# A change to a kernel

A Trainium2 kernel in Tile. Each change is traced through the code before it is run; then its result is given, and at the end why.

## The inputs

From the reference program:

~~~python
D_MODEL = 1024
BATCH = 1
SEQ = 1024
DEPTH = 1
DEC_BATCH = 1
DEC_SEQ = 64
PAST_LEN = 512
CHUNK = 64
Q_BLOCK = 128
EPS = 1e-6
MLA_HEADS = 4
Q_LORA = 384
KV_LORA = 256
QK_NOPE = 128
QK_ROPE = 64
QK_DIM = QK_NOPE + QK_ROPE
V_DIM = 128
ROPE_THETA = 10000.0
MLA_WIDTH = MLA_HEADS * V_DIM
GLA_HEADS = 4
GLA_DK = 64
GLA_DV = 128
GLA_GATE_RANK = 16
GLA_TAU = 16.0
GLA_WIDTH = GLA_HEADS * GLA_DV
MIX_WIDTH = MLA_WIDTH + GLA_WIDTH
IN_SPLITS = (Q_LORA, KV_LORA, QK_ROPE, GLA_HEADS * GLA_DK, GLA_HEADS * GLA_DK, GLA_WIDTH, GLA_GATE_RANK, GLA_WIDTH)
IN_COLS = Q_LORA + KV_LORA + QK_ROPE + 2 * GLA_HEADS * GLA_DK + GLA_WIDTH + GLA_GATE_RANK + GLA_WIDTH
D_FF = 4 * D_MODEL
kernel_name = 'hymba_mla_gla_adaln_stream_step'
_drawn_inputs = setup_inputs
def setup_inputs(seed: int = 0) -> dict:
    key = jax.random.key(seed)
    ks = jax.random.split(key, 28)
    def nrm(k, shape, s):
        return jax.random.normal(k, shape, jnp.float32) * s
    def gain(k, shape):
        return 1.0 + 0.02 * jax.random.normal(k, shape, jnp.float32)
    return {
        'x_prompt': nrm(ks[0], (BATCH, SEQ, D_MODEL), 1.0),
        'x_sample': nrm(ks[1], (DEC_BATCH, DEC_SEQ, D_MODEL), 1.0),
        'cache_mla_latent': nrm(ks[2], (DEPTH, DEC_BATCH, PAST_LEN, KV_LORA), 1.0),
        'cache_mla_krope': nrm(ks[3], (DEPTH, DEC_BATCH, PAST_LEN, QK_ROPE), 1.0),
        'state_gla': nrm(ks[4], (DEPTH, DEC_BATCH, GLA_HEADS, GLA_DK, GLA_DV), 1.0),
        'c_prompt': nrm(ks[5], (BATCH, D_MODEL), 1.0),
        'c_sample': nrm(ks[6], (DEC_BATCH, D_MODEL), 1.0),
        'w_ada': nrm(ks[7], (DEPTH, D_MODEL, 6 * D_MODEL), D_MODEL ** -0.5),
        'b_ada': nrm(ks[8], (DEPTH, 6 * D_MODEL), 0.02),
        'g_norm1': gain(ks[9], (DEPTH, D_MODEL)),
        'w_in': nrm(ks[10], (DEPTH, D_MODEL, IN_COLS), D_MODEL ** -0.5),
        'g_q_lora': gain(ks[11], (DEPTH, Q_LORA)),
        'w_uq': nrm(ks[12], (DEPTH, Q_LORA, MLA_HEADS * QK_DIM), Q_LORA ** -0.5),
        'g_kv_lora': gain(ks[13], (DEPTH, KV_LORA)),
        'w_ukv': nrm(ks[14], (DEPTH, KV_LORA, MLA_HEADS * (QK_NOPE + V_DIM)), KV_LORA ** -0.5),
        'g_q_head': gain(ks[15], (DEPTH, QK_DIM)),
        'g_k_head': gain(ks[16], (DEPTH, QK_DIM)),
        'w_gate_up': nrm(ks[17], (DEPTH, GLA_GATE_RANK, GLA_HEADS * GLA_DK), GLA_GATE_RANK ** -0.5),
        'b_gate_up': nrm(ks[18], (DEPTH, GLA_HEADS * GLA_DK), 0.1),
        'g_gla_out': gain(ks[19], (DEPTH, GLA_WIDTH)),
        'w_out': nrm(ks[20], (DEPTH, MIX_WIDTH, D_MODEL), MIX_WIDTH ** -0.5),
        'g_norm2': gain(ks[21], (DEPTH, D_MODEL)),
        'w_up': nrm(ks[22], (DEPTH, D_MODEL, D_FF), D_MODEL ** -0.5),
        'w_down': nrm(ks[23], (DEPTH, D_FF, D_MODEL), D_FF ** -0.5),
    }
def setup_inputs(seed=0):
    import zlib
    import numpy as np
    out = dict(_drawn_inputs(seed))
    spreads = {}
    factors = {'cache_mla_krope': 4.311,
     'g_norm1': 3.115,
     'g_q_lora': 24.199,
     'g_kv_lora': 7.148,
     'g_q_head': 25.071,
     'g_k_head': 23.158,
     'g_gla_out': 22.333,
     'g_norm2': 10.261}
    for name, (base, spread) in spreads.items():
        noise = np.random.default_rng([zlib.crc32(name.encode()), seed]).standard_normal(out[name].shape)
        drawn = base * np.exp(spread * noise) if base else spread * noise
        out[name] = __import__('jax').numpy.asarray(drawn.astype(out[name].dtype))
    for name, factor in factors.items():
        out[name] = (out[name] * factor).astype(out[name].dtype)
    return out
~~~

## The kernel

This version passes the check below. Parts that the changes do not touch are left out, as marked.

~~~python
from contextlib import ExitStack
import numpy as np
import concourse.bass as bass
import concourse.tile as tile
from concourse import mybir
from concourse.masks import make_identity
from concourse._compat import with_exitstack
F32 = mybir.dt.float32
F32R = mybir.dt.float32r
I32 = mybir.dt.int32
AF = mybir.ActivationFunctionType
ALU = mybir.AluOpType
AX = mybir.AxisListType
PSUM = bass.MemoryType.PSUM
DRAM = bass.MemoryType.DRAM
P = 128
D = 1024
KT = D // P
SEQ = 1024
DEC = 64
PAST = 512
TOK = SEQ + DEC
H = 4
FF = 4096
EPS = 1e-6
NEG = -3.0e38
TILES = [(i * P, P) for i in range(8)] + [(SEQ, DEC)]
HT = TOK // 2
CHUNKS = [(0, 384), (384, 384), (768, 320)]
SCALE = 192 ** -0.5
def f32(ap):
    return ap.bitcast(F32)
# ... lines 33 to 35 left out
def interleave(gens, rest=()):
    t = 0.0
    streams = [g if isinstance(g, Stream) else Stream(g) for g in gens]
    for s in streams:
        s.ready = 0.0
    while any(s not in rest for s in streams):
        able = [s for s in streams if s.cond is None or s.cond()]
        assert able, "streams wait for each other"
        ready = [s for s in able if s.ready <= t]
        if not ready:
            t = min(s.ready for s in able)
            continue
        s = ready[0]
        try:
            pe, wait, s.cond = next(s.gen)
            t += pe
            s.ready = t + wait
        except StopIteration:
            s.cond = None
            streams.remove(s)
@with_exitstack
def layer(ctx: ExitStack, tc: tile.TileContext, I, O):
    nc = tc.nc
    ACT, DVE, POOL, PE, SP = nc.scalar, nc.vector, nc.gpsimd, nc.tensor, nc.sync
    const = ctx.enter_context(tc.tile_pool(reuse_waits="tile", name="const", bufs=1))
    dram = ctx.enter_context(tc.tile_pool(name="dram", bufs=1, space=DRAM))
    psA = ctx.enter_context(tc.tile_pool(name="psA", bufs=4, space=PSUM))
    psT = ctx.enter_context(tc.tile_pool(name="psT", bufs=2, space=PSUM))
    psG = ctx.enter_context(tc.tile_pool(name="psG", bufs=2, space=PSUM))
    def mm_bank():
        return psA.tile([P, 512], F32, name="mm")
    def tp_bank():
        return psT.tile([P, 512], F32, name="tp")
    def g_bank():
        return psG.tile([P, 512], F32, name="g")
    def mm3(out, ah, al, bh, bl, first, last):
        PE.matmul(out, lhsT=ah, rhs=bh, start=first, stop=False)
        PE.matmul(out, lhsT=ah, rhs=bl, start=False, stop=False)
# ... lines 74 to 79 stand in the diff
                       ("g_q_lora", 3), ("g_kv_lora", 2), ("g_gla_out", 4)):
        ACT.dma_start(vs[row:row + rows], I[name].rearrange("a (r p) -> (a r) p", p=P))
        row += rows
    ACT.dma_start(vs[89:90], I["g_q_head"][:, 0:P])
    ACT.dma_start(vs[90:91], I["g_k_head"][:, 0:P])
    ident = const.tile([P, P], F32, name="ident")
    make_identity(nc, ident)
    mhalf = const.tile([P, 4], F32, name="mhalf")
    POOL.memset(mhalf, -0.5)
    scT = const.tile([P, KT, 32], F32, name="scT")
    POOL.memset(scT, 0.0)
    ones = const.tile([P, P], F32, name="ones")
    POOL.memset(ones, 1.0)
    def rstd(out, ss, n, w, inv, eps=EPS):
        POOL.tensor_scalar(out=out, in0=ss, scalar1=inv, scalar2=eps, op0=ALU.mult, op1=ALU.add)
        POOL.tensor_tensor(out=out, in0=out, in1=mhalf[:n, :w], op=ALU.pow)
    vT = const.tile([P, 91], F32, name="vT")
    pv = tp_bank()
    PE.transpose(pv[:, 0:91], vs, ident[:91, :91])
    DVE.tensor_copy(vT, pv[:, 0:91])
    cT, g1T, g2T, bT = vT[:, 0:16], vT[:, 16:24], vT[:, 24:32], vT[:, 32:80]
    gqlT, gkvT, gglT, gqhT, gkhT = vT[:, 80:83], vT[:, 83:85], vT[:, 85:89], vT[:, 89:90], vT[:, 90:91]
    ACT.activation(scT[:, :, 0:2], cT.rearrange("p (s k) -> p k s", s=2), AF.Silu)
    tc.keep_in_program_order(ACT.preload_act_table_set("natural_log_exp_and_others"))
    modT = const.tile([P, 6, KT, 2], F32, name="modT")
    G12 = const.tile([P, 2, KT, 2], F32, name="G12")
    kraw = const.tile([P, 13, 64], F32, name="kraw")
    mscq = const.tile([P, 9], F32, name="mscq")
    cq_d = dram.tile([P, 3, TOK], F32, name="cq_d")
    lat_d = dram.tile([P, 2, TOK], F32, name="lat_d")
# ... lines 110 to 117 stand in the diff
            was[k] = wpool.tile([P, D], F32, name=tag)
            SP.dma_start(was[k], I["w_ada"][k * P:(k + 1) * P, m * D:(m + 1) * D])
        for k in range(ahead):
            load(k)
        acc = None
        for k in range(KT):
            yield 0, 3500, None
            if acc is None:
                acc = bank()
            for j in range(4):
                PE.matmul(acc[32 * j:32 * j + 32, 0:256], lhsT=scT[:, k, :], rhs=was[k][:, 256 * j:256 * (j + 1)],
                          start=(k == 0), stop=(k == KT - 1), tile_position=(0, 32 * j))
            if k + ahead < KT:
                load(k + ahead)
# ... lines 132 to 140 stand in the diff
            PE.transpose(tp[:, hf * P:(hf + 1) * P], ms[:, hf * P:(hf + 1) * P], ident)
        src = tp[:, 0:256].rearrange("p (h j r) -> p j h r", h=2, r=32)[:, :, :, 0:2]
        bia = bT[:, 8 * m:8 * m + 8].rearrange("p (j h s) -> p j h s", h=2, s=1).broadcast_to([P, 4, 2, 2])
        DVE.tensor_tensor(out=modT[:, m].rearrange("p (j h) s -> p j h s", h=2), in0=src, in1=bia, op=ALU.add)
        if m in (1, 4):
            i, gT = (0, g1T) if m == 1 else (1, g2T)
            DVE.tensor_scalar(out=G12[:, i], in0=modT[:, m], scalar1=1.0, scalar2=None, op0=ALU.add)
            DVE.tensor_tensor(out=G12[:, i], in0=G12[:, i],
                              in1=gT.rearrange("p (k s) -> p k s", s=1).broadcast_to([P, KT, 2]), op=ALU.mult)
        yield 300, 0, None
    def normed_T(xt, xn, n, sm, put):
        st = sm.tile([P, 2], F32, name="st")
        ACT.activation(xn[:n], xt[:n], AF.Square, accum_out=st[:n, 0:1])
        rstd(st[:n, 1:2], st[:n, 0:1], n, 1, 1.0 / D)
        DVE.tensor_scalar(out=xn[:n], in0=xt[:n], scalar1=st[:n, 1:2], scalar2=None, op0=ALU.mult)
        yield 0, 3500, None
        for half in range(2):
            tp = tp_bank()
            for k in range(4):
                kt = 4 * half + k
                PE.transpose(tp[:, k * P:k * P + n], xn[:n, kt * P:(kt + 1) * P], ident[:n, :n])
            put(half, heads(tp)[:, :, :n])
            yield 450, 0, None
    wctx = ctx.enter_context(ExitStack())
    wp = wctx.enter_context(tc.tile_pool(reuse_waits="tile", name="wp", bufs=2, side="right"))
    rawp = wctx.enter_context(tc.tile_pool(reuse_waits="tile", name="rawp", bufs=3, side="right"))
    groups = {}
    def load_group(key, src, nk, n, step=2, after=None):
        if after is not None:
            yield 0, 0, after
        wh = wp.tile([P, nk, n], F32R, name="wh")
        wl = wp.tile([P, nk, n], F32R, name="wl")
        units = [(k, min(step, nk - k)) for k in range(0, nk, step)]
        raws = {}
        def load(u):
            k, kn = units[u]
            raws[u] = rawp.tile([P, kn, n], F32, name="raw")
            SP.dma_start(raws[u], src[k * P:(k + kn) * P].rearrange("(k p) n -> p k n", p=P))
        for u in range(min(3, len(units))):
            load(u)
        yield 0, 4000, None
        for u, (k, kn) in enumerate(units):
            ACT.copy(wh[:, k:k + kn], raws[u])
            DVE.tensor_tensor(out=wl[:, k:k + kn], in0=raws[u], in1=f32(wh[:, k:k + kn]), op=ALU.subtract)
            if u + 3 < len(units):
                load(u + 3)
            yield 0, 1500, None
        groups[key] = (wh, wl)
    done = set()
    def has(*keys):
        return lambda: all(k in done or k in groups for k in keys)
    hctx = ctx.enter_context(ExitStack())
    hpool = hctx.enter_context(tc.tile_pool(reuse_waits="tile", name="hpool", bufs=1, side="right"))
    hh = hpool.tile([P, KT, TOK], F32R, name="hh")
    hl = hpool.tile([P, KT, TOK], F32R, name="hl")
    with ExitStack() as dctx:
        wap = dctx.enter_context(tc.tile_pool(reuse_waits="tile", name="wap", bufs=5))
        xq = dctx.enter_context(tc.tile_pool(reuse_waits="tile", name="xq", bufs=2))
        sm = dctx.enter_context(tc.tile_pool(reuse_waits="tile", name="sm", bufs=3))
        hf = xq.tile([P, KT, TOK], F32, name="hf", bufs=1)
        def x_tiles():
            for i, (off, n) in enumerate(TILES):
                xt = xq.tile([P, D], F32, name="xt", bufs=3)
                SP.dma_start(xt[:n], I["x_sample"] if i == 8 else I["x_prompt"][off:off + n])
                xn = xq.tile([P, D], F32, name="xn")
                def put(half, src):
                    eng = ACT.copy if half else DVE.tensor_copy
                    eng(hf[:, 4 * half:4 * half + 4, off:off + n], src)
# ... lines 209 to 213 left out
        for (c0, cn) in CHUNKS:
            for kt in range(KT):
# ... lines 216 to 219 left out
                cs = slice(c0, c0 + cn)
# ... lines 221 to 224 left out
    def attn_pool(name, bufs):
        return actx.enter_context(tc.tile_pool(reuse_waits="tile", name=name, bufs=bufs))
# ... lines 227 to 229 left out
    with ExitStack() as gctx:
        big = gctx.enter_context(tc.tile_pool(reuse_waits="tile", name="big", bufs=1))
        gw = gctx.enter_context(tc.tile_pool(reuse_waits="tile", name="gw", bufs=2))
        sm = gctx.enter_context(tc.tile_pool(reuse_waits="tile", name="smg", bufs=2))
# ... lines 234 to 260 left out
        def loader():
            for j, (key, a, b) in enumerate(GROUPS):
                after = None if j < 2 else has("end " + GROUPS[j - 2][0])
                yield from load_group(key, w_in_cols(a, b), 8, b - a, after=after)
                if j in (1, 3, 5, 6):
                    yield from mod_vec({1: 2, 3: 3, 5: 4, 6: 5}[j], rawp, "raw", dp, mm_bank, 3)
            yield from load_group("UK", I["w_ukv"], 2, 1024, step=1, after=has("end Q1"))
            yield from load_group("UQ", I["w_uq"], 3, 768, step=1, after=has("end D1"))
        def columns(key, m, c0, cn):
            wh, wl = groups[key]
            ms = slice(P * m, P * m + P)
# ... lines 272 to 277 left out
        def rows(key, off, n, w):
            wh, wl = groups[key]
# ... lines 280 to 285 left out
        def main():
# ... lines 287 to 316 left out
                    a = gw.tile([P, 384], F32, name="sq")
# ... lines 318 to 337 left out
            def sums(g, c, cn, sq):
                pm = g_bank()
# ... lines 340 to 342 left out
                for j0, j1, n in ((0, 3, P),) if c < 2 else ((0, 2, P), (2, 3, DEC)):
                    dst = mscq[:n, 3 * c + j0:3 * c + j1]
# ... lines 345 to 348 left out
            for g, key in enumerate(("Q0", "Q0", "Q1")):
                yield 0, 0, has(key)
                for c, (c0, cn) in enumerate(CHUNKS):
                    ps = yield from columns(key, g % 2, c0, cn)
                    sq = gw.tile([P, 384], F32, name="sq")
# ... lines 354 to 398 left out
        def gla():
            rot = 0
            tail = None
            for i, (off, n) in enumerate(TILES):
# ... lines 403 to 436 left out
                be = sm.tile([P, 2], F32, name="be")
# ... lines 438 to 447 left out
                dg = sm.tile([P, 4], F32, name="dg")
# ... lines 449 to 457 left out
                for lv, hf in enumerate(halves):
# ... lines 459 to 479 left out
                    if lv == 2:
# ... lines 481 to 494 left out
                        if i >= 7:
                            dst = O["st_s"] if smp else O["st_p"]
# ... lines 497 to 519 left out
                def tail(off=off, n=n, og=og):
# ... lines 521 to 523 left out
                    mo = gw.tile([P, H, P], F32, name="mog", bufs=1)
# ... lines 525 to 531 left out
        weights, lats = Stream(loader()), Stream(latents())
        interleave([weights, gla(), main(), lats], rest=(weights, lats))
# ... lines 534 to 545 left out
        POOL.tensor_tensor(out=tab.rearrange("p t c d -> p (t c) d"), in0=tabk.rearrange("p t c d -> p (t c) d"),
                           in1=grow[:, w:w + 1].broadcast_to([P, 16, 64]), op=ALU.mult)
# ... lines 548 to 554 left out
    def get_T(pool, src, nb, off, n, tag):
        raw = pool.tile([P, nb, P], F32, name=tag, bufs=1)
# ... lines 557 to 562 left out
        POOL.tensor_tensor(out=cl[:, :, :n], in0=raw[:, :, :n], in1=f32(ch[:, :, :n]), op=ALU.subtract)
        return ch, cl
    def keys_values(lh, ll, ki, tab, n, kv, slot):
        ukh, ukl = groups["UK"]
        kn = kw.tile([P, H, P], F32, name="kn")
# ... lines 568 to 572 left out
        DVE.tensor_tensor(out=a[:n, 0], in0=kraw[:n, ki], in1=tabk[:n, tab, 0], op=ALU.mult)
        POOL.tensor_tensor(out=t_[:n, 0], in0=kraw[:n, ki], in1=tabk[:n, tab, 1], op=ALU.mult)
        DVE.tensor_tensor(out=R[:n, 0, :, 0:32], in0=a[:n, :, 0:32].broadcast_to([n, 2, 32]),
                          in1=t_[:n, :, 32:64].broadcast_to([n, 2, 32]), op=ALU.subtract)
        POOL.tensor_tensor(out=R[:n, 0, :, 32:64], in0=a[:n, :, 32:64].broadcast_to([n, 2, 32]),
                           in1=t_[:n, :, 0:32].broadcast_to([n, 2, 32]), op=ALU.add)
# ... lines 579 to 590 left out
        POOL.tensor_scalar(out=ss[:n, 0:4], in0=ss[:n, 0:4], scalar1=ss[:n, 8:9], scalar2=None, op0=ALU.add)
        rstd(ss[:n, 4:8], ss[:n, 0:4], n, 4, 1.0 / 192)
        rs = ss[:n, 4:8].rearrange("p (h o) -> p h o", o=1).broadcast_to([n, H, P])
        DVE.tensor_tensor(out=kn[:n], in0=kn[:n], in1=rs, op=ALU.mult)
        POOL.tensor_tensor(out=kr[:n], in0=R[:n].rearrange("p t d c -> p t (d c)").broadcast_to([n, H, P]),
                           in1=rs, op=ALU.mult)
        cs = slice(P * slot, P * slot + n)
        yield 0, 4500, None
        tp = heads(tp_bank())
# ... lines 600 to 602 left out
        DVE.scalar_tensor_tensor(out=kv.kl[:, :, cs], in0=tp[:, :, :n], scalar=gkhT, in1=f32(kv.kh[:, :, cs]),
                                 op0=ALU.mult, op1=ALU.subtract)
        yield 450, 800, None
        tp = heads(tp_bank())
# ... lines 607 to 609 left out
        DVE.tensor_tensor(out=kv.kr[64:P, :, cs], in0=tp[64:P, :, :n], in1=f32(kv.kr[64:P, :, cs]), op=ALU.subtract)
        yield 450, 0, None
    qts = {}
    def queries(i, ch, cl_, n, tab):
# ... lines 614 to 624 left out
        sq = qw.tile([P, 192], F32, name="qsq", bufs=1)
        for hd in range(H):
            ACT.activation(sq[:n], qn[:n, hd], AF.Square, accum_out=ss[:n, hd:hd + 1])
        POOL.tensor_scalar(out=ss[:n, 4:8], in0=ss[:n, 0:4], scalar1=192.0 / 192 ** 2, scalar2=epsq[:n, i:i + 1],
                           op0=ALU.mult, op1=ALU.add)
        POOL.tensor_tensor(out=ss[:n, 4:8], in0=ss[:n, 4:8], in1=mhalf[:n], op=ALU.pow)
        POOL.tensor_scalar(out=ss[:n, 0:4], in0=ss[:n, 4:8], scalar1=SCALE, scalar2=None, op0=ALU.mult)
        POOL.tensor_scalar(out=ss[:n, 4:8], in0=ss[:n, 4:8], scalar1=-SCALE, scalar2=None, op0=ALU.mult)
        a = qw.tile([P, H, 64], F32, name="qa", bufs=1)
        t_ = qw.tile([P, H, 64], F32, name="qt", bufs=1)
        cs = tabq[:n, tab:tab + 1, 0].broadcast_to([n, H, 64])
        sn = tabq[:n, tab:tab + 1, 1].broadcast_to([n, H, 64])
        POOL.tensor_tensor(out=a[:n], in0=qn[:n, :, P:192], in1=cs, op=ALU.mult)
        DVE.tensor_tensor(out=t_[:n], in0=qn[:n, :, P:192], in1=sn, op=ALU.mult)
# ... lines 639 to 646 left out
        tp = heads(tp_bank())
# ... lines 648 to 650 left out
        DVE.scalar_tensor_tensor(out=ql[:, :, :n], in0=tp[:, :, :n], scalar=gqhT, in1=f32(qh[:, :, :n]),
                                 op0=ALU.mult, op1=ALU.subtract)
        yield 450, 800, None
        tp = heads(tp_bank())
# ... lines 655 to 657 left out
        DVE.tensor_tensor(out=qrl[:, :, :n], in0=tp[:, :, :n], in1=f32(qrh[:, :, :n]), op=ALU.subtract)
# ... lines 659 to 661 left out
    def attend(i, hd, n, off, kvs, nkeys, masked):
        qh, ql, qrh, qrl, rq = qts[i]
        st = aw.tile([P, 8], F32, name="sta", bufs=4)
# ... lines 665 to 679 left out
        DVE.tensor_tensor(out=st[:n, 2:3], in0=st[:n, 0:1], in1=rq[:n, 4 + hd:5 + hd], op=ALU.mult)
# ... lines 681 to 694 left out
        def pv(args):
            pt, k0, kn_ = args
            for k in range(kn_):
                kt = k0 + k
# ... lines 699 to 701 left out
        for k0 in range(0, nkt, 4):
# ... lines 703 to 705 left out
            full = 0
# ... lines 707 to 722 left out
            mos[i] = aw.tile([P, H, P], F32, name="mo")
# ... lines 724 to 728 left out
    ORDER = [8] + list(range(8))
    def attended(i):
        return lambda: state["done"].get(i, 0) == H
    def past_keys():
        kvS.append(KV(kvA, 512))
        kvN.append(KV(kvA, 64))
        for t in range(4):
# ... lines 736 to 745 left out
            DVE.tensor_tensor(out=ll, in0=v, in1=f32(lh), op=ALU.subtract)
# ... lines 747 to 749 left out
    def new_keys(i):
        off, n = TILES[i]
        yield 0, 0, has(f"lat {i}")
# ... lines 753 to 760 left out
        done.add(f"k {i}")
    def keys_stream():
        for i in range(8):
            if i == 0:
                kvs.append(KV(kvB, 512))
            if i == 4:
                yield 0, 0, attended(8)
                kvs.append(KV(kvA, 512))
            yield from new_keys(i)
    def queries_stream():
        for w, i in enumerate(ORDER):
            off, n = TILES[i]
            yield 0, 0, has("UQ")
            craw = get_T(qw, cq_d, 3, off, n, "cqr")
            yield 0, 2500, None
            ch, cl_ = split_T(qw, craw, 3, n, "cq")
            yield 0, 1500, attended(ORDER[w - 2]) if w >= 2 else None
            yield from queries(i, ch, cl_, n, 4 if i == 8 else i)
            for hd in range(H):
                units.append((i, hd))
        done.add("proj end")
    def worker():
        while True:
            yield 0, 0, lambda: units or "proj end" in done
            if not units:
                return
            i, hd = units.pop(0)
            off, n = TILES[i]
            nch = 2 if i >= 4 else 1
            yield 0, 0, lambda: f"k {i}" in done and state["banks"] + nch <= 4
            state["banks"] += nch
            if i == 8:
                yield from attend(i, hd, n, off, [kvS[0], kvN[0]], PAST + DEC, False)
            else:
                yield from attend(i, hd, n, off, kvs, off + P, True)
# ... lines 796 to 805 stand in the diff
    DVE.tensor_scalar(out=epsq[:DEC, 8:9], in0=mscq[:DEC, 8:9], scalar1=EPS / 384.0, scalar2=EPS * EPS,
                      op0=ALU.mult, op1=ALU.add)
# ... lines 808 to 814 stand in the diff
    X = {ij: apool.tile([P, 4, HT], F32, name=f"x{ij}") for ij in (11, 12, 21, 22)}
    AH, AL = {}, {}
# ... lines 817 to 922 stand in the diff
        rr[0] += 1
        return (mm_bank, mm_bank, mm_bank, mm_bank, tp_bank, tp_bank, g_bank, g_bank)[rr[0] % 8]()
    with ExitStack() as uctx:
        ap_ = uctx.enter_context(tc.tile_pool(reuse_waits="tile", name="ap", bufs=1))
        for arr, j in ((AH, 6), (AH, 5), (AH, 2), (AL, 2), (AH, 3), (AH, 4), (AL, 3)):
            arr[j] = ap_.tile([P, 4, HT], F32R, name=f"{'ah' if arr is AH else 'al'}{j}")
        sq_ = uctx.enter_context(tc.tile_pool(reuse_waits="tile", name="sq", bufs=6))
        tq = uctx.enter_context(tc.tile_pool(reuse_waits="tile", name="tq", bufs=2))
        rawu = uctx.enter_context(tc.tile_pool(reuse_waits="tile", name="rawu", bufs=4))
        wq = uctx.enter_context(tc.tile_pool(reuse_waits="tile", name="wq", bufs=1))
        warr = {}
        def tokens():
            def part(j, x, k, cs, eng):
                split(AH[j][:, k, cs], AL[j][:, k, cs], x, eng)
            for cs in HALVES:
                for k in range(4):
                    t = tq.tile([P, 512], F32, name=f"t{1 + k % 2}")[:, 0:HT // 2]
                    sub(t, X[22][:, k, cs], X[11][:, k, cs], DVE)
                    part(2, t, k, cs, DVE)
                yield 0, 500, None
            done.add("tokens 2")
            yield 0, 500, has("rest 0")
            for j, x in ((3, 11), (4, 22), (5, 21), (6, 12)):
                for n, cs in enumerate(HALVES):
                    for k in range(4):
                        part(j, X[x][:, k, cs], k, cs, POOL if (k + n) % 2 else DVE)
                yield 0, 500, None
                done.add(f"tokens {j}")
                if j < 6:
                    AL[j + 1] = apool.tile([P, 4, HT], F32R, name=f"al{j + 1}", tag=f"x{x}")
# ... lines 953 to 955 left out
        slots = [(wq.tile([P, 4, P], F32R, name=f"wh{n}"), wq.tile([P, 4, P], F32R, name=f"wl{n}")) for n in range(8)]
        turn, held = [], {}
        def weights():
            raws = {}
            def put(j, src, eng):
                n = (turn[-1] + 1) % len(slots) if turn else 0
                turn.append(n)
                if n in held:
                    yield 0, 0, has(held[n])
                held[n] = f"p {j} {len(warr[j])}"
                split(*slots[n], src, eng)
                warr[j].append(slots[n])
            def first(j):
                for f in (j, j + 16):
                    t = rawu.tile([P, KT, P], F32, name="ru")
                    SP.dma_start(t, I["w_up"][:, f * P:(f + 1) * P].rearrange("(k p) n -> p k n", p=P))
# ... lines 972 to 1002 left out
        acc = {}
        def up():
            def product(j, i, h):
                yield 0, 0, lambda: len(warr.get(j, ())) > i and (i < 2 or f"tokens {i}" in done)
                wh, wl = warr[j][i]
                b, hs = bank()[:, 0:HT // 2], HALVES[h]
# ... lines 1009 to 1011 left out
                def st(n):
                    if (j, n) not in acc:
                        acc[j, n] = sq_.tile([P, HT], F32, name="st")
                    return acc[j, n]
                def add(out, a):
                    DVE.tensor_tensor(out=st(out)[:, hs], in0=st(a)[:, hs], in1=b, op=ALU.add)
# ... lines 1018 to 1057 left out
    with ExitStack() as dctx:
        PAIRS = (2, 2, 3, 3, 3, 3)
        SETS = 6
        def pool(name, bufs):
            return dctx.enter_context(tc.tile_pool(reuse_waits="tile", name=name, bufs=bufs))
        ep = pool("ep", 1)
        E = [ep.tile([P, 4, HT], F32, name=f"e{i}") for i in range(4)]
        rawd = [pool("rawd0", 4)]
# ... lines 1066 to 1068 left out
        tq = pool("tq2", 3)
        xp = pool("xp", 5)
# ... lines 1071 to 1073 left out
        raws = {}
        def load(j, h):
            w = rawd[h].tile([P, D], F32, name=f"rw{h}")
            SP.dma_start(w, I["w_down"][(j + 16 * h) * P:(j + 16 * h + 1) * P])
            u = rawd[h].tile([P, TOK], F32, name=f"ru{h}")
            SP.dma_start(u, u_d[j + 16 * h])
            raws[j, h] = (w, u)
        def operands():
# ... lines 1082 to 1084 left out
            def step(i, j):
# ... lines 1086 to 1115 left out
                wh, wl = wa_.tile([P, 512], F32R, name="wh"), wa_.tile([P, 512], F32R, name="wl")
# ... lines 1117 to 1122 left out
            for g, n in enumerate(PAIRS):
                for i in range(7):
                    for j in range(j0, j0 + n):
                        if len(order) >= SETS:
                            yield 0, 0, has("prod %d %d" % order[len(order) - SETS])
                        arrs.setdefault((g, i), []).append(step(i, j))
                        order.append((g, i))
                        if i in (3, 6) and j + 4 < 16:
                            load(j + 4, i // 6)
                        yield 0, 1500, None
                j0 += n
            done.add("operands")
        def down():
            for g in range(len(PAIRS)):
                for i in range(7):
                    for m in range(4):
                        yield from down_part(g, i, m)
                        if g == len(PAIRS) - 1:
                            finish(i, m)
                    done.add(f"prod {g} {i}")
        def down_part(g, i, m):
            ms = slice(m * P, m * P + P)
            for hs in HALVES:
                b = bank()[:, 0:HT // 2]
                for p in range(PAIRS[g]):
                    yield 0, 0, lambda: len(arrs.get((g, i), ())) > p
                    wh, wl, uh, ul = arrs[g, i][p]
                    mm3(b, wh[:, ms], wl[:, ms], uh[:, hs], ul[:, hs], p == 0, p == PAIRS[g] - 1)
                    yield 340, 0, None
                if g == 0:
                    ACT.copy(E[i][:, m, hs], b)
                else:
                    DVE.tensor_tensor(out=E[i][:, m, hs], in0=E[i][:, m, hs], in1=b, op=ALU.add)
        ready = []
        def finish(i, m):
            e1, e5, e6, e7, e4, e3, e2 = (e[:, m] for e in E)
            def add(o, a, eng):
                eng.tensor_tensor(out=o, in0=o, in1=a, op=ALU.add)
            if i == 0:
                add(e2, e1, DVE)
            elif i == 1:
                add(e3, e5, DVE)
            elif i == 2:
                add(e6, e1, DVE)
                add(e3, e6, DVE)
            elif i == 3:
                add(e7, e6, DVE)
                add(e4, e7, DVE)
                add(e5, e7, POOL)
                ready.append(e5)
            else:
                ready.append((e4, e3, e2)[i - 4])
# ... lines 1175 to 1195 stand in the diff
                load_x(r)
            yield 0, 0, has("operands")
# ... lines 1198 to 1228 stand in the diff
    ang = np.arange(SEQ, dtype=np.float32)[:, None] * inv[None, :]
    cos, sin = np.cos(ang).astype(np.float32), np.sin(ang).astype(np.float32)
    tab = np.concatenate([cos, cos, sin, sin], axis=1).reshape(8, P, P).transpose(1, 0, 2)
    masks = np.zeros((P, 7, 64), np.int32)
    s = np.arange(P)[:, None]
    t = np.arange(64)[None, :]
    for lv in range(7):
        hf = 64 >> lv
        masks[:, lv] = (s // (2 * hf) == t // hf) & (s % (2 * hf) < hf)
    ind = np.zeros((P, 2), np.float32)
    ind[:64, 0] = 1.0
# ... lines 1240 to 1246 stand in the diff
         ("st_s", (4, 64, 128), (1, 1, 4, 64, 128))]
_SHAPES = {"x_prompt": (SEQ, D), "x_sample": (DEC, D), "cache_mla_latent": (PAST, 256), "cache_mla_krope": (PAST, 64),
           "state_gla": (4, 64, 128), "w_ada": (D, 6 * D), "w_in": (D, 2256), "w_uq": (384, 768), "w_ukv": (256, 1024),
           "w_gate_up": (16, 256), "w_out": (D, D), "w_up": (D, FF), "w_down": (FF, D)}
def kernel(**inputs):
    import concourse.bacc as bacc
    from concourse.bass_utils import run_bass_kernel_spmd
    nc = bacc.Bacc("TRN2", target_bir_lowering=False, num_devices=1)
    arrays, I, O = {}, {}, {}
    data = {}
# ... lines 1257 to 1262 stand in the diff
        I[name] = nc.dram_tensor("in_" + name, a.shape, mybir.dt.from_np(a.dtype), kind="ExternalInput").ap()
    for name, shape, _ in _OUTS:
        O[name] = nc.dram_tensor("out_" + name, shape, F32, kind="ExternalOutput").ap()
    with tile.TileContext(nc, **TCKW) as tc:
# ... lines 1267 to 1270 stand in the diff
~~~

## The check

Each version is built for the chip and then run in the instruction-level simulator with its race detector on. The run must end, and the outputs must be finite and agree with the reference within bounds. A version can fail by a data race, a semaphore race, a deadlock, NaN or inf, wrong values, a read of memory that it has not written, or a refusal by the build. The simulator fills memory that was never written with NaN and refuses most reads of bytes that still belong to an earlier tile. Tile gives a tile its slot at its first write; tiles of one tag take their slots in the order in which the code first writes them, while other ready work may be reordered; a deadlock over slots is found when the kernel is built. The race detector takes semaphore waits and drains, with what follows from them, as order. Queue order serves between TensorE's matmuls and transposes, except in the row-tile case below; on another engine it does not order a compute instruction's write after an earlier compute instruction's read, whatever the distance. It also counts as data races, when nothing orders them, two engines on one PSUM bank and 32-partition quadrant, reads included; two matmuls from different row tiles of one tiling mode into one bank and quadrant; and two Pool instructions in which different Q7 cores both read or both write the same 16 partitions, the cores being counted from each operand's start partition. A wait on an engine's compute instruction covers its earlier compute instructions. Most reads of SBUF or PSUM bytes last written under another tensor's name are refused, padding included.

## Change 1, to the kernel above

~~~diff
--- before.py
+++ after.py
@@ -74,6 +74,11 @@
         PE.matmul(out, lhsT=al, rhs=bh, start=False, stop=last)
     def heads(ap):
         return ap.rearrange("p (h t) -> p h t", h=H)
+    def split(hi, lo, src, eng):
+        ACT.copy(hi, src)
+        eng.tensor_tensor(out=lo, in0=src, in1=f32(hi), op=ALU.subtract)
+    def sub(out, a, b, eng):
+        eng.tensor_tensor(out=out, in0=a, in1=b, op=ALU.subtract)
     vs = const.tile([91, P], F32, name="vs")
     row = 0
     for name, rows in (("c_prompt", 8), ("c_sample", 8), ("g_norm1", 8), ("g_norm2", 8), ("b_ada", 48),
@@ -110,8 +115,7 @@
     r_d = dram.tile([P, H, TOK], F32, name="r_d")
     mix_d = dram.tile([P, 8, TOK], F32, name="mix_d")
     u_d = dram.tile([32, P, TOK], F32, name="u_d")
-    x2_d = dram.tile([TOK, D], F32, name="x2_d")
-    gt_d = dram.tile([2, D], F32, name="gt_d")
+    x2_d = dram.tile([P, 8, TOK], F32, name="x2_d")
     def mod_vec(m, wpool, tag, mpool, bank, ahead):
         was = {}
         def load(k):
@@ -132,9 +136,6 @@
             yield 500, 0, None
         ms = mpool.tile([P, 256], F32, name="lat", bufs=2)
         ACT.copy(ms, acc[:, 0:256])
-        if m == 2:
-            for j in range(4):
-                SP.dma_start(gt_d[:, 256 * j:256 * j + 256], ms[32 * j:32 * j + 2])
         yield 0, 1000, None
         tp = tp_bank()
         for hf in range(2):
@@ -796,10 +797,31 @@
             state["done"][i] = state["done"].get(i, 0) + 1
             if state["done"][i] == H:
                 ACT.dma_start(mix_d[:, 0:4, off:off + n], mos[i][:, :, :n])
-    def wo_loader():
+    wo = []
+    def wo_loader(blocks, new):
+        raws = {}
+        def load(m):
+            raws[m] = rawp.tile([P, KT, P], F32, name="raw")
+            SP.dma_start(raws[m], I["w_out"][:, m * P:(m + 1) * P].rearrange("(k p) n -> p k n", p=P))
+        for m in blocks[:3]:
+            load(m)
+        yield 0, 4000, None
+        for u, m in enumerate(blocks):
+            k = 0
+            while k < KT:
+                n, o = divmod(8 * m + k, 20)
+                if n == len(wo):
+                    wo.append(new())
+                kn = min(KT, k + 20 - o)
+                split(wo[n][0][:, o:o + kn - k], wo[n][1][:, o:o + kn - k], raws[m][:, k:kn], DVE)
+                k = kn
+            if u + 3 < len(blocks):
+                load(blocks[u + 3])
+            done.add(f"wo {m}")
+            yield 0, 1500, None
+    def wo_early():
         yield 0, 0, has("proj end")
-        yield from load_group("O0", I["w_out"][:, 0:320], 8, 320)
-        yield from load_group("O1", I["w_out"][:, 320:640], 8, 320)
+        yield from wo_loader(range(5), lambda: [wp.tile([P, 20, P], F32R, name=n) for n in ("wh", "wl")])
     interleave([weights, past_keys(), lats], rest=(weights,))
     hctx.close()
     DVE.tensor_scalar(out=epsq[:, 0:8], in0=mscq[:, 0:8], scalar1=EPS / 384.0, scalar2=EPS * EPS, op0=ALU.mult, op1=ALU.add)
@@ -808,7 +830,7 @@
     kvB = attn_pool("kvB", 1)
     qw = attn_pool("qw", 2)
     aw = attn_pool("aw", 2)
-    interleave([weights, wo_loader(), keys_stream(), queries_stream(), worker(), worker(), worker(), worker()])
+    interleave([weights, wo_early(), keys_stream(), queries_stream(), worker(), worker(), worker(), worker()])
     actx.close()
     apx = ctx.enter_context(ExitStack())
     apool = apx.enter_context(tc.tile_pool(reuse_waits="tile", name="apool", bufs=1))
@@ -817,106 +839,107 @@
     for j in range(2):
         AH[j] = apool.tile([P, 4, HT], F32R, name=f"ah{j}")
         AL[j] = apool.tile([P, 4, HT], F32R, name=f"al{j}")
-    def split(hi, lo, src, eng):
-        ACT.copy(hi, src)
-        eng.tensor_tensor(out=lo, in0=src, in1=f32(hi), op=ALU.subtract)
-    def sub(out, a, b, eng):
-        eng.tensor_tensor(out=out, in0=a, in1=b, op=ALU.subtract)
     T1, T2 = slice(0, HT), slice(HT, TOK)
     HALVES = (slice(0, HT // 2), slice(HT // 2, HT))
-    WORDER = (8, 0, 4, 1, 5, 2, 6, 3, 7)
+    HW = HT // 2
+    def place(c):
+        h, hs = divmod(c, 2)
+        if hs == 0:
+            return h, HALVES[0], ((0, 512 * h, HW, 0),)
+        return h, HALVES[1], ((0, 512 * h + HW, 512 - HW, 0), (1, SEQ + 32 * h, 32, 512 - HW))
     with ExitStack() as octx:
         ow = octx.enter_context(tc.tile_pool(reuse_waits="tile", name="ow", bufs=1))
-        gbc = ow.tile([P, 2, D], F32, name="gbc")
-        x2p = octx.enter_context(tc.tile_pool(reuse_waits="tile", name="x2p", bufs=2))
-        ow2 = octx.enter_context(tc.tile_pool(reuse_waits="tile", name="ow2", bufs=1))
-        woh = ow2.tile([P, KT, 384], F32R, name="woh")
-        wol = ow2.tile([P, KT, 384], F32R, name="wol")
         xw = octx.enter_context(tc.tile_pool(reuse_waits="tile", name="xw", bufs=2))
-        sm = octx.enter_context(tc.tile_pool(reuse_waits="tile", name="smo", bufs=3))
-        def loader():
-            for k in range(0, KT, 2):
-                raw = rawp.tile([P, 2, 384], F32, name="raw")
-                SP.dma_start(raw, I["w_out"][k * P:(k + 2) * P, 640:1024].rearrange("(k p) n -> p k n", p=P))
-                yield 0, 2500, None
-                ACT.copy(woh[:, k:k + 2], raw)
-                DVE.tensor_tensor(out=wol[:, k:k + 2], in0=raw, in1=f32(woh[:, k:k + 2]), op=ALU.subtract)
-            groups["O2"] = (woh, wol)
-        def gate_rows():
-            bbc = x2p.tile([P, D], F32, name="x2")
-            SP.dma_start(bbc, I["b_ada"][:, 2 * D:3 * D].broadcast_to([P, D]))
-            for s in range(2):
-                SP.dma_start(gbc[:, s], gt_d[s:s + 1].broadcast_to([P, D]))
-                POOL.tensor_tensor(out=gbc[:, s], in0=gbc[:, s], in1=bbc, op=ALU.add)
-        COLS = ((0, 320), (320, 320), (640, 384))
-        x2s = {}
+        WORDER = (0, 2, 1, 3)
+        sums = {}
+        def rows_of(c, k):
+            h, hs, _ = place(c)
+            return X[10 * (h + 1) + 1 + k // 4][:, k % 4, hs]
         def main():
             ld = {}
-            def load(i):
-                off, n = TILES[i]
-                xt = xw.tile([P, D], F32, name="xo")
-                mx = xw.tile([P, 8, P], F32, name="mx", bufs=1)
-                SP.dma_start(mx[:, :, :n], mix_d[:, :, off:off + n])
-                rr = xw.tile([P, H, P], F32, name="rr", bufs=1)
-                SP.dma_start(rr[:, :, :n], r_d[:, :, off:off + n])
-                SP.dma_start(xt[:n], I["x_sample"] if i == 8 else I["x_prompt"][off:off + n])
-                ld[i] = (xt, mx, rr)
-            load(WORDER[0])
-            gate_rows()
-            for w, i in enumerate(WORDER):
-                off, n = TILES[i]
-                s = int(i == 8)
-                xt, mx, rr = ld.pop(i)
-                ACT.activation(rr[:, :, :n], rr[:, :, :n], AF.Silu)
-                POOL.tensor_tensor(out=mx[:, 4:8, :n], in0=mx[:, 4:8, :n], in1=rr[:, :, :n], op=ALU.mult)
-                mh = xw.tile([P, 8, P], F32R, name="mh")
-                ml = xw.tile([P, 8, P], F32R, name="ml")
-                ACT.copy(mh[:, :, :n], mx[:, :, :n])
-                DVE.tensor_tensor(out=ml[:, :, :n], in0=mx[:, :, :n], in1=f32(mh[:, :, :n]), op=ALU.subtract)
-                if w + 1 < 9:
+            def load(c):
+                h, hs, parts = place(c)
+                mx = [xw.tile([P, 4, HW], F32, name="mx") for _ in range(2)]
+                rr = xw.tile([P, 4, HW], F32, name="rr", bufs=1)
+                for _, t0, n, o in parts:
+                    SP.dma_start(mx[0][:, :, o:o + n], mix_d[:, 0:4, t0:t0 + n])
+                    SP.dma_start(rr[:, :, o:o + n], r_d[:, :, t0:t0 + n])
+                    SP.dma_start(mx[1][:, :, o:o + n], mix_d[:, 4:8, t0:t0 + n])
+                for b in range(2):
+                    SP.dma_start(X[10 * (h + 1) + 1 + b][:, :, hs],
+                                 I["x_T"][512 * b:512 * b + 512, c * HW:(c + 1) * HW].rearrange("(k p) n -> p k n", p=P))
+                ld[c] = mx, rr
+            load(0)
+            for w, c in enumerate(WORDER):
+                _, _, parts = place(c)
+                mx, rr = ld.pop(c)
+                ACT.activation(rr, rr, AF.Silu)
+                mh = xw.tile([P, 8, HW], F32R, name="mh")
+                ml = xw.tile([P, 8, HW], F32R, name="ml")
+                split(mh[:, 0:4], ml[:, 0:4], mx[0], DVE)
+                POOL.tensor_tensor(out=mx[1], in0=mx[1], in1=rr, op=ALU.mult)
+                split(mh[:, 4:8], ml[:, 4:8], mx[1], DVE)
+                if w + 1 < 4:
                     load(WORDER[w + 1])
-                x2 = x2p.tile([P, D], F32, name="x2")
-                for g, (a, w) in enumerate(COLS):
-                    yield 0, 0, has(f"O{g}")
-                    wh, wl = groups[f"O{g}"]
-                    po = mm_bank()
+                acc = xw.tile([P, HW], F32, name="acc")
+                for m in range(8):
+                    yield 0, 0, has(f"wo {m}")
+                    po = mm_bank()[:, 0:HW]
                     for kt in range(KT):
-                        mm3(po[:n, :w], mh[:, kt, :n], ml[:, kt, :n], wh[:, kt, :w], wl[:, kt, :w], kt == 0, kt == KT - 1)
-                        yield 1.25 * w, 0, None
-                    DVE.tensor_tensor(out=x2[:n, a:a + w], in0=po[:n, :w], in1=gbc[:n, s, a:a + w], op=ALU.mult)
-                    POOL.tensor_tensor(out=x2[:n, a:a + w], in0=x2[:n, a:a + w], in1=xt[:n, a:a + w], op=ALU.add)
-                SP.dma_start(x2_d[off:off + n], x2[:n])
-                x2s[i] = (x2, xt)
-                done.add(f"x2 {i}")
+                        n, o = divmod(8 * m + kt, 20)
+                        mm3(po, wo[n][0][:, o], wo[n][1][:, o], mh[:, kt], ml[:, kt], kt == 0, kt == KT - 1)
+                        yield 340, 0, None
+                    x2 = rows_of(c, m)
+                    for s, _, n, o in parts:
+                        DVE.scalar_tensor_tensor(out=x2[:, o:o + n], in0=po[:, o:o + n], scalar=modT[:, 2, m, s:s + 1],
+                                                 in1=x2[:, o:o + n], op0=ALU.mult, op1=ALU.add)
+                    SP.dma_start(x2_d[:, m, c * HW:(c + 1) * HW], x2)
+                    if m == 0:
+                        ACT.activation(acc, x2, AF.Square)
+                    else:
+                        sq = xw.tile([P, HW], F32, name="sq")
+                        ACT.activation(sq, x2, AF.Square)
+                        POOL.tensor_tensor(out=acc, in0=acc, in1=sq, op=ALU.add)
+                sums[c] = acc
+                done.add(f"x2 {c}")
         def norm2():
-            for i in WORDER:
-                off, n = TILES[i]
-                s = int(i == 8)
-                yield 0, 0, has(f"x2 {i}")
-                x2, xt = x2s.pop(i)
-                parts = ((10, 0, 32, 512), (20, 32, 64, 512)) if s else ((10 if i < 4 else 20, 0, P, P * (i % 4)),)
-                def put(half, src):
-                    for k in range(4):
-                        kt = 4 * half + k
-                        for row, a, b, c in parts:
-                            dst = X[row + 1 + half][:, k, c:c + b - a]
-                            if k % 2:
-                                ACT.activation(dst, src[:, k, a:b], AF.Identity, scale=G12[:, 1, kt, s:s + 1],
-                                               bias=modT[:, 3, kt, s:s + 1])
-                            else:
-                                DVE.tensor_scalar(out=dst, in0=src[:, k, a:b], scalar1=G12[:, 1, kt, s:s + 1],
-                                                  scalar2=modT[:, 3, kt, s:s + 1], op0=ALU.mult, op1=ALU.add)
-                yield from normed_T(x2, xt, n, sm, put)
-                cs = slice(512, HT) if s else slice(P * (i % 4), P * (i % 4) + P)
-                if s or i < 4:
-                    split(AH[0][:, :, cs], AL[0][:, :, cs], X[11][:, :, cs], POOL)
-                    split(AH[1][:, :, cs], AL[1][:, :, cs], X[12][:, :, cs], DVE)
-                if s or i >= 4:
-                    sub(X[11][:, :, cs], X[11][:, :, cs], X[21][:, :, cs], DVE)
-                    POOL.tensor_tensor(out=X[21][:, :, cs], in0=X[21][:, :, cs], in1=X[22][:, :, cs], op=ALU.add)
-                    sub(X[12][:, :, cs], X[12][:, :, cs], X[22][:, :, cs], POOL)
-                    DVE.tensor_tensor(out=X[12][:, :, cs], in0=X[12][:, :, cs], in1=X[11][:, :, cs], op=ALU.add)
-        interleave([loader(), norm2(), main()])
+            for c in WORDER:
+                h, hs, parts = place(c)
+                yield 0, 0, has(f"x2 {c}")
+                acc = sums.pop(c)
+                blocks = ((0, P), (P, P), (2 * P, HW - 2 * P))
+                pm = tp_bank()
+                for j, (o, n) in enumerate(blocks):
+                    PE.matmul(pm[:n, j:j + 1], lhsT=acc[:, o:o + n], rhs=ones[:, 0:1], start=True, stop=True)
+                st = xw.tile([P, 3], F32, name="st")
+                for a, b, n in ((0, 2, P), (2, 3, blocks[2][1])):
+                    DVE.tensor_scalar(out=st[:n, a:b], in0=pm[:n, a:b], scalar1=1.0 / D, scalar2=EPS, op0=ALU.mult, op1=ALU.add)
+                    POOL.tensor_tensor(out=st[:n, a:b], in0=st[:n, a:b], in1=mhalf[:n, 0:b - a], op=ALU.pow)
+                dg = xw.tile([P, 3, P], F32, name="dg", bufs=1)
+                for j, (o, n) in enumerate(blocks):
+                    DVE.tensor_scalar(out=dg[:n, j, :n], in0=ident[:n, :n], scalar1=st[:n, j:j + 1], scalar2=None, op0=ALU.mult)
+                yield 0, 3000, None
+                bc = tp_bank()
+                for j, (o, n) in enumerate(blocks):
+                    PE.matmul(bc[:, o:o + n], lhsT=ones[:n, :], rhs=dg[:n, j, :n], start=True, stop=True)
+                yield 600, 0, None
+                for k in range(8):
+                    x = rows_of(c, k)
+                    for s, _, n, o in parts:
+                        xs = x[:, o:o + n]
+                        DVE.scalar_tensor_tensor(out=xs, in0=xs, scalar=G12[:, 1, k, s:s + 1], in1=bc[:, o:o + n],
+                                                 op0=ALU.mult, op1=ALU.mult)
+                        ACT.activation(xs, xs, AF.Identity, bias=modT[:, 3, k, s:s + 1])
+                if h == 0:
+                    split(AH[0][:, :, hs], AL[0][:, :, hs], X[11][:, :, hs], POOL)
+                    split(AH[1][:, :, hs], AL[1][:, :, hs], X[12][:, :, hs], DVE)
+                else:
+                    sub(X[11][:, :, hs], X[11][:, :, hs], X[21][:, :, hs], DVE)
+                    POOL.tensor_tensor(out=X[21][:, :, hs], in0=X[21][:, :, hs], in1=X[22][:, :, hs], op=ALU.add)
+                    sub(X[12][:, :, hs], X[12][:, :, hs], X[22][:, :, hs], POOL)
+                    DVE.tensor_tensor(out=X[12][:, :, hs], in0=X[12][:, :, hs], in1=X[11][:, :, hs], op=ALU.add)
+        late = wo_loader(range(5, 8), lambda: [ow.tile([P, 24, P], F32R, name=n) for n in ("woh", "wol")])
+        interleave([late, norm2(), main()])
     wctx.close()
     rr = [0]
     def bank():
@@ -1175,21 +1198,15 @@
         ROWS = tuple((int(r // 4 < 2), r % 4 + 4 * (r // 4 in (0, 2))) for r in range(16))
         ld = {}
         XT = 5 * [None] + ["rw0", "ru0", "rw1", "ru1"] + 3 * ["rw0", "ru0"] + [None]
-        def rows_of(dram_p, dram_s, th, cs):
-            return (dram_p[512 * th:512 * th + 512, cs].rearrange("(t p) c -> p t c", p=P),
-                    dram_s[32 * th:32 * th + 32, cs])
         def load_x(r):
             th, mo = ROWS[r]
-            cs, tag = slice(P * mo, P * mo + P), XT[r]
+            tag = XT[r]
             if tag is None:
-                xr = xp.tile([P, 5 * P], F32, name="xr")
+                xr = xp.tile([P, HT], F32, name="xr")
             else:
-                xr = rawd[int(tag[2])].tile([P, TOK if tag[1] == "u" else D], F32, name=tag)[:, 0:5 * P]
-            xr = xr.rearrange("p (t c) -> p t c", c=P)
-            p_, s_ = rows_of(x2_d, x2_d[SEQ:TOK], th, cs)
-            SP.dma_start(xr[:, 0:4], p_)
-            SP.dma_start(xr[0:32, 4], s_)
-            ld[r] = xr, cs
+                xr = rawd[int(tag[2])].tile([P, TOK if tag[1] == "u" else D], F32, name=tag)[:, 0:HT]
+            SP.dma_start(xr, x2_d[:, mo, HT * th:HT * th + HT])
+            ld[r] = xr
         def x2_loads():
             yield 0, 0, lambda: (len(PAIRS) - 1, 0) in arrs
             for r in range(9):
@@ -1198,31 +1215,19 @@
             for r in range(9, 15):
                 load_x(r)
             done.add("x2 loads")
-        def outputs(w):
+        def outputs():
             yield 0, 0, has("x2 loads")
-            for r in range(w, 16, 2):
+            for r in range(16):
                 yield 0, 500, lambda: len(ready) > r
                 c, (th, mo) = ready[r], ROWS[r]
-                xr, cs = ld.pop(r)
-                yt = tq.tile([P, HT], F32, name="tu")
-                ACT.activation(yt[:, 0:512], c[:, 0:512], AF.Copy, scale=modT[:, 5, mo, 0:1])
-                ACT.activation(yt[:, 512:HT], c[:, 512:HT], AF.Copy, scale=modT[:, 5, mo, 1:2])
-                yield 0, 1500, None
-                tp = bank()
-                for t in range(4):
-                    PE.transpose(tp[:, P * t:P * t + P], yt[:, P * t:P * t + P], ident)
-                DVE.tensor_tensor(out=xr[:, 0:4], in0=tp.rearrange("p (t c) -> p t c", c=P), in1=xr[:, 0:4], op=ALU.add)
-                yield 450, 0, None
-                tp = bank()
-                PE.transpose(tp[0:32, 0:P], yt[:, 512:HT], ident)
-                DVE.tensor_tensor(out=xr[0:32, 4], in0=tp[0:32, 0:P], in1=xr[0:32, 4], op=ALU.add)
-                p_, s_ = rows_of(O["y_p"], O["y_s"], th, cs)
-                SP.dma_start(p_, xr[:, 0:4])
-                SP.dma_start(s_, xr[0:32, 4])
-                yield 110, 0, None
+                xr = ld.pop(r)
+                for s, a, b in ((0, 0, 512), (1, 512, HT)):
+                    DVE.scalar_tensor_tensor(out=xr[:, a:b], in0=c[:, a:b], scalar=modT[:, 5, mo, s:s + 1], in1=xr[:, a:b],
+                                             op0=ALU.mult, op1=ALU.add)
+                SP.dma_start(O["y_T"][mo * P:(mo + 1) * P, HT * th:HT * th + HT], xr)
                 if r == 2:
                     load_x(15)
-        interleave([operands(), x2_loads(), outputs(0), outputs(1), down()])
+        interleave([operands(), x2_loads(), outputs(), down()])
 def _tables():
     half = 32
     inv = np.power(np.float32(10000.0), -np.arange(half, dtype=np.float32) / np.float32(half)).astype(np.float32)
@@ -1240,7 +1245,8 @@
     ind[64:, 1] = 1.0
     return {"k_rope_tab": np.ascontiguousarray(tab), "gla_masks": masks, "gla_ind": ind}
 TCKW = {}
-_OUTS = [("y_p", (SEQ, D), (1, SEQ, D)), ("y_s", (DEC, D), (1, DEC, D)),
+ORDER = np.r_[0:512, SEQ:SEQ + 32, 512:SEQ, SEQ + 32:TOK]
+_OUTS = [("y_T", (D, TOK), None),
          ("lat_p", (SEQ, 256), (1, 1, SEQ, 256)), ("kr_p", (SEQ, 64), (1, 1, SEQ, 64)),
          ("st_p", (4, 64, 128), (1, 1, 4, 64, 128)),
          ("lat_s", (DEC, 256), (1, 1, DEC, 256)), ("kr_s", (DEC, 64), (1, 1, DEC, 64)),
@@ -1257,6 +1263,7 @@
     for name, a in inputs.items():
         a = np.asarray(a)
         data[name] = np.ascontiguousarray(a.reshape(_SHAPES.get(name, (1, a.size))))
+    data["x_T"] = np.ascontiguousarray(np.concatenate([data["x_prompt"], data["x_sample"]])[ORDER].T)
     data.update(_tables())
     for name, a in data.items():
         arrays["in_" + name] = a
@@ -1267,4 +1274,7 @@
         layer(tc, I, O)
     r = run_bass_kernel_spmd(nc, [arrays], core_ids=[0])
     got = r.results[0]
-    return tuple(np.asarray(got["out_" + name]).reshape(full) for name, _, full in _OUTS)
+    y = np.empty((TOK, D), np.float32)
+    y[ORDER] = np.asarray(got["out_y_T"]).T
+    return (y[:SEQ].reshape(1, SEQ, D), y[SEQ:].reshape(1, DEC, D),
+            *(np.asarray(got["out_" + name]).reshape(full) for name, _, full in _OUTS[1:]))
~~~

### Trace

1. Diff by hunk.
   - `split` and `sub` move to the top.
   - `x2_d` becomes `[P, 8, TOK]`; `gt_d` and its DMAs go.
   - `wo_loader(blocks, new)` writes 128-column blocks of `w_out` through tag "raw" into the list `wo`; `wo_early` runs blocks 0 to 4 with `wp` tiles "wh"/"wl".
   - The output projection turns column-major over four chunks of 272 tokens, with new `ow` and `xw` tiles, sums through `pm` and a broadcast through `bc`. A late loader takes blocks 5 to 7 into `ow` tiles "woh"/"wol".
   - The tail writes `y_T` directly, without transposes.
   - The host adds `x_T`, `ORDER` and the inverse permutation.

2. Does the move of `split` and `sub` change anything? They use only `ACT`, `f32` and the engine argument, all bound earlier. The later definitions are removed, and remaining callers find the outer ones. Closed.

3. `wo_early` by hand. Index: `n, o = divmod(8 * m + k, 20)`.
   - m=0, k=0: (0, 0), kn=min(8, 20)=8, writing `wo[0][...][:, 0:8]`.
   - m=1: (0, 8), kn=min(8, 12)=8.
   - m=2: (0, 16), kn=min(8, 4)=4, writing 16:20; then k=4 gives (1, 0), kn=min(8, 24)=8, writing 0:4.
   - m=3: 24 gives (1, 4). m=4: 32 gives (1, 12), writing 12:20.

   Two pairs of 20 slabs are filled exactly, and `wp` has bufs=2. A slab tile is 20*128*4 = 10240 bytes, as the old 8*320*4. The slots came from UK and UQ; remaining key work reads UK without depending on `wo`, so their release does not depend on the new tiles. Closed.

4. The late loader: `late = wo_loader(range(5, 8), lambda: [ow.tile([P, 24, P], F32R, name=n) for n in ("woh", "wol")])`. On entry `len(wo)` is 2.
   - m=5, k=0: divmod(40, 20) = (2, 0); `n == len(wo)`, so the first "woh"/"wol" pair is appended; kn=8, slabs 0:8.
   - m=6: 48 gives (2, 8); kn=min(8, 12)=8, slabs 8:16.
   - m=7, k=0: 56 gives (2, 16); kn=min(8, 0+20-16)=4, slabs 16:20.
   - m=7, k=4: 60 gives (3, 0). `len(wo)` is 3, so `n == len(wo)` holds again and a second "woh"/"wol" pair is made; slabs 0:4 receive k=4..7.

   The tile has 24 slabs, the number needed for blocks 5 to 7, but the divisor stays 20. Its slabs 20 to 23 are never used, and the last four slabs go to a second tile.

5. Do both tiles have space? `ow` is opened with `bufs=1`, and neither `tile` call gives `bufs` or another tag. Tiles with one name share the pool's slots, as "raw" and "wh" do throughout. So `wo[3]` needs the slot of `wo[2]`, and gets it only after the last access of `wo[2]`.

6. Who reads `wo[2]`? In `main`, `n, o = divmod(8 * m + kt, 20)` followed by `mm3(po, wo[n][0][:, o], ...)`. For the first chunk, m=5 and m=6 read `wo[2]`; m=7, kt=0..3 reads `wo[2]` slabs 16..19; m=7, kt=4..7 reads `wo[3]` slabs 0..3. The chunks follow `WORDER = (0, 2, 1, 3)`, so `wo[2]` is read again in chunks 2, 1 and 3, last at chunk 3, m=7, kt=3.

   The tracing generator itself does not stop: `has("wo 7")` is satisfied when the split instructions have been emitted. The dependency lies in the instructions. The first write of `wo[3]` (an ACT copy) waits for chunk 3's reads of `wo[2]`. Chunk 0's m=7 matmuls at kt=4 read `wo[3]` and wait for that write.

7. Could reordering run all `wo[2]` reads first? Chunk 0's m=7 group opened `po` with `start` at kt=0 and must finish at kt=7 before its evacuation, `scalar_tensor_tensor` into `x2`. `mm_bank` has four banks. Chunk 2's m=0..7 and the later chunks' blocks take 24 more banks of tag "mm", first written in code order. Four outputs after chunk 0's m=7 (its own bank included among the live ones) exhaust the pool: that bank cannot be released before `wo[3]` arrives, yet with three others cycling the later groups could in principle go on until chunk 2's m=7, then chunk 1's and chunk 3's, each holding a bank.

   Other links therefore need a look. `mh` and `ml` have two slots each; chunk 0's `mh` is still needed by kt=4..7 of m=7, and chunk 2's likewise by its own m=7. Chunk 1's `mh` is the third tile of the tag and needs chunk 0's slot or chunk 2's. So chunk 1's matmuls, including its reads of `wo[2]`, wait for chunk 0's or chunk 2's m=7 to end. The cycle is closed on every schedule: `wo[3]` write → chunk 1's reads of `wo[2]` → chunk 1's `mh` write → chunk 0's or chunk 2's m=7, kt=4 reads → `wo[3]` write.

8. Space: `HW` is 272. `xw` holds mx 8704, rr 4352, mh 17408, ml 17408, acc 2176, sq 2176, dg 1536 and a little `st`; `ow` holds 24576. That is about 78.4 KB, against roughly 71 KB in the replaced block, so growth is near 7 KB. The whole total cannot be formed, since constants and other pool tiles are left out; no refusal follows from the printed lines.

9. Remaining places, briefly.
   - `pm[:n, j:j+1]`: three start-and-stop matmuls to separate columns; none accumulates later, and the Trainium skill says a `first_mm` clears bits, not data. The rows read are exactly the rows written: 128, 128, 16.
   - `bc[:, o:o+n]` covers 0:272 with K = n rows of `dg[:n, j, :n]`, all written. POOL touches only `st`, `acc`, `mx` and SBUF `X`; none is PSUM.
   - `place`: chunk 1 takes tokens 272..511 and 1024..1055, 240+32=272. `ORDER` lists columns in that layout, so `x_T`, `x2_d` and `y_T` agree, the final column being index 1087.
   - In the tail, `xr` at [P, HT] is filled by one DMA and added to `c` by the gate column; `ru` slices of width 544 fit.

10. Weighing: layout, slices and operands hold. The fault is certain: block 7's second half opens a second tile in a one-slot tag while the first is needed by matmuls that depend on the second. The forecast is a slot deadlock, found when the kernel is built. A space refusal is only a remote alternative.

Verdict before the run: it deadlocks (chance of passing: 3 in 100).

### Result

The version deadlocked.

~~~text
DeadlockException: Deadlock detected!
Tile woh_7006 (needed by I-7008, InstTensorCopy from kernel.py::78) is waiting for a slot of tag 'woh' (without tag= or offset=, a tile's tag is its name) of pool 'ow' (bufs=1); all of that tag's slots are held by woh_6962.
Tile mh_7467 (needed by I-7469, InstTensorCopy from kernel.py::78) is waiting for a slot of tag 'mh' (without tag= or offset=, a tile's tag is its name) of pool 'xw' (bufs=2); all of that tag's slots are held by mh_6905, mh_7172.
Tile mx_7474 (needed by I-7477, InstDMACopy from kernel.py::865) is waiting for a slot of tag 'mx' (without tag= or offset=, a tile's tag is its name) of pool 'xw' (bufs=2); all of that tag's slots are held by mx_7179, mx_7180.
If the tiles on a line above must be live at the same time, raise bufs= for their tag or give some of them another tag.
  line 1273, in kernel: with tile.TileContext(nc, **TCKW) as tc:
~~~

## Trying a fix

Steps 4 to 7 found it: `woh_7006` is `wo[3]`, `woh_6962` is `wo[2]`; `mh_7467` is chunk 1's, behind chunks 0 and 2 (`mh_6905`, `mh_7172`), and `mx_7474`, chunk 3's, waits behind it. One shared index must put slabs 40 to 63 into the 24-slab pair.

~~~diff
--- before.py
+++ after.py
@@ -799,4 +799,7 @@
                 ACT.dma_start(mix_d[:, 0:4, off:off + n], mos[i][:, :, :n])
     wo = []
+    def slab(i):
+        n = min(i // 20, 2)
+        return n, i - 20 * n
     def wo_loader(blocks, new):
         raws = {}
@@ -810,8 +813,8 @@
             k = 0
             while k < KT:
-                n, o = divmod(8 * m + k, 20)
+                n, o = slab(8 * m + k)
                 if n == len(wo):
                     wo.append(new())
-                kn = min(KT, k + 20 - o)
+                kn = min(KT, k + (20, 20, 24)[n] - o)
                 split(wo[n][0][:, o:o + kn - k], wo[n][1][:, o:o + kn - k], raws[m][:, k:kn], DVE)
                 k = kn
@@ -887,5 +890,5 @@
                     po = mm_bank()[:, 0:HW]
                     for kt in range(KT):
-                        n, o = divmod(8 * m + kt, 20)
+                        n, o = slab(8 * m + kt)
                         mm3(po, wo[n][0][:, o], wo[n][1][:, o], mh[:, kt], ml[:, kt], kt == 0, kt == KT - 1)
                         yield 340, 0, None
~~~

Blocks 5, 6 and 7 now fill slabs 0:8, 8:16 and 16:24 of one pair, so `wo[3]` and its wait disappear; early indices stay as they were. Both users share `slab`, and with 24 as the limit block 7 ends after one step. No tile grows. The risk is a second fault that the build never reached: a race or a value. The layouts checked by hand agree. Chance of passing: 85 in 100.

The patched version passed the check.

The pass confirms that the slot wait is gone, with no further deadlock, race or wrong value; the patched version was not run on a chip. It cures the fault: blocks 5 to 7 now stay in one pair, and the four edits ran together. No order is added, and nothing of the change is given up. The space doubt in the forecast is settled too. The printed lines show no other place to mend.

## Why change 1 failed

The deciding rule, that tiles of one tag share `bufs` slots and a full tag makes the next tile wait, is in the message. Before the change, "woh" and "wol" were each allocated once and held all of columns 640 to 1023, so neither tag ever needed a second slot. No program is built from the failing version, so nothing reaches a chip.

The trace in hindsight. The forecast was right, and steps 4 to 7 decided it.

Step 7 is false in "Four outputs after chunk 0's m=7 (its own bank included among the live ones) exhaust the pool": that group holds one bank and the other three cycle, as its next clause admits. The message names no "mm" wait; the cycle over `mh` carries the step.

Step 2 is false in "They use only `ACT`, `f32` and the engine argument": `split` and `sub` also use `ALU.subtract`, bound at the top of the module, so the conclusion stands.

Step 9 is false in "POOL touches only `st`, `acc`, `mx` and SBUF `X`": it also reads `rr`, `sq`, `mhalf` and `AH[0]` and writes `AL[0]`, all SBUF.

Step 8 could not total the space because of left-out lines; the pass of the patched version settles that doubt.

To carry over. When a flat index is cut into tiles of unequal size, run the divisor through to the last index and count the tiles allocated against the `bufs` of their tag. If there is one too many, follow who still reads the first tile in later trips of the loop: the new tile waits for those reads, and it is a deadlock if one of them in turn waits for the new tile.
